# Pool-engine ordering in the window-attention key and query preparation (zeroed key halves, duplicated query halves)

A Trainium2 kernel in raw Bass, reviewed for correctness before it was run.

## The reference

~~~python
import math
import jax, jax.numpy as jnp
from jax import lax
import numpy as np
D_MODEL = 1024
BATCH = 1
SEQ = 512
DEPTH = 2
N_A = DEPTH // 2
N_B = DEPTH - N_A
PLE_DIM = 256
N_HEADS = 16
HEAD_DIM = 64
ROPE_DIM = 32
QK_DIM = HEAD_DIM + ROPE_DIM
Q_LORA = 384
KV_LORA = 256
MIX_WIDTH = N_HEADS * HEAD_DIM
MLA_IN = Q_LORA + KV_LORA + ROPE_DIM + MIX_WIDTH
SB_IN = 2 * MIX_WIDTH
ROPE_THETA = 10000.0
Q_BLOCK = 128
EPS = 1e-6
def rmsnorm(x, g):
    xf = x.astype(jnp.float32)
    y = xf * lax.rsqrt(jnp.mean(xf * xf, axis=-1, keepdims=True) + EPS)
    return (y * g.astype(jnp.float32)).astype(x.dtype)
def rope(x, pos):
    half = ROPE_DIM // 2
    inv = 1.0 / (ROPE_THETA ** (jnp.arange(half, dtype=jnp.float32) / half))
    ang = pos.astype(jnp.float32)[..., None] * inv
    cos = jnp.cos(ang)[:, :, None, :]
    sin = jnp.sin(ang)[:, :, None, :]
    x1 = x[..., :half].astype(jnp.float32)
    x2 = x[..., half:].astype(jnp.float32)
    out = jnp.concatenate([x1 * cos - x2 * sin, x2 * cos + x1 * sin], axis=-1)
    return out.astype(x.dtype)
def _blocks(q):
    B, H, S, d = q.shape
    nb = S // Q_BLOCK
    return q.reshape(B, H, nb, Q_BLOCK, d).transpose(2, 0, 1, 3, 4), nb
def _unblocks(o):
    nb, B, H, qb, d = o.shape
    return o.transpose(1, 2, 0, 3, 4).reshape(B, H, nb * qb, d)
def causal_softmax_attention(q, k, v):
    S = q.shape[2]
    qb, nb = _blocks(q)
    s_idx = jnp.arange(S)
    scale = QK_DIM ** -0.5
    def one(args):
        qi, bi = args
        t_idx = bi * Q_BLOCK + jnp.arange(Q_BLOCK)
        logits = jnp.einsum('bhqd,bhkd->bhqk', qi, k,
                            preferred_element_type=jnp.float32) * scale
        mask = s_idx[None, :] <= t_idx[:, None]
        w = jax.nn.softmax(jnp.where(mask, logits, -jnp.inf), axis=-1)
        return jnp.einsum('bhqk,bhkd->bhqd', w.astype(v.dtype), v)
    return _unblocks(lax.map(one, (qb, jnp.arange(nb))))
def stick_breaking_attention(q, k, v):
    S = q.shape[2]
    qb, nb = _blocks(q)
    s_idx = jnp.arange(S)
    scale = HEAD_DIM ** -0.5
    def one(args):
        qi, bi = args
        t_idx = bi * Q_BLOCK + jnp.arange(Q_BLOCK)
        z = jnp.einsum('bhqd,bhkd->bhqk', qi, k,
                       preferred_element_type=jnp.float32) * scale
        mask = s_idx[None, :] < t_idx[:, None]
        log_beta = jax.nn.log_sigmoid(z)
        log_one_minus = jnp.where(mask, jax.nn.log_sigmoid(-z), 0.0)
        tail = lax.cumsum(log_one_minus, axis=log_one_minus.ndim - 1,
                          reverse=True) - log_one_minus
        a = jnp.where(mask, jnp.exp(log_beta + tail), 0.0)
        return jnp.einsum('bhqk,bhkd->bhqd', a.astype(v.dtype), v)
    return _unblocks(lax.map(one, (qb, jnp.arange(nb))))
def mla_layer(x, positions, ln_g, w_in, q_norm_g, kv_norm_g, w_q_up, w_kv_up,
              q_head_g, k_head_g, w_out):
    B, S, _ = x.shape
    h = rmsnorm(x, ln_g)
    proj = h @ w_in
    c_q, c_kv, k_rope, gate = jnp.split(
        proj, [Q_LORA, Q_LORA + KV_LORA, Q_LORA + KV_LORA + ROPE_DIM], axis=-1)
    q = (rmsnorm(c_q, q_norm_g) @ w_q_up).reshape(B, S, N_HEADS, QK_DIM)
    kv = (rmsnorm(c_kv, kv_norm_g) @ w_kv_up).reshape(B, S, N_HEADS, 2 * HEAD_DIM)
    k_nope, v = kv[..., :HEAD_DIM], kv[..., HEAD_DIM:]
    k = jnp.concatenate(
        [k_nope, jnp.broadcast_to(k_rope[:, :, None, :], (B, S, N_HEADS, ROPE_DIM))], axis=-1)
    q = rmsnorm(q, q_head_g)
    k = rmsnorm(k, k_head_g)
    q = jnp.concatenate([q[..., :HEAD_DIM], rope(q[..., HEAD_DIM:], positions)], axis=-1)
    k = jnp.concatenate([k[..., :HEAD_DIM], rope(k[..., HEAD_DIM:], positions)], axis=-1)
    o = causal_softmax_attention(q.transpose(0, 2, 1, 3), k.transpose(0, 2, 1, 3),
                                 v.transpose(0, 2, 1, 3))
    o = o.transpose(0, 2, 1, 3).reshape(B, S, MIX_WIDTH) * jax.nn.silu(gate)
    return x + o @ w_out
def sb_layer(x, k_sh, v_sh, ln_g, w_in, w_out):
    B, S, _ = x.shape
    h = rmsnorm(x, ln_g)
    q, gate = jnp.split(h @ w_in, [MIX_WIDTH], axis=-1)
    q = q.reshape(B, S, N_HEADS, HEAD_DIM).transpose(0, 2, 1, 3)
    o = stick_breaking_attention(q, k_sh, v_sh)
    o = o.transpose(0, 2, 1, 3).reshape(B, S, MIX_WIDTH) * jax.nn.silu(gate)
    return x + o @ w_out
def first_inputs(seed: int = 0) -> dict:
    key = jax.random.key(seed)
    ks = jax.random.split(key, 24)
    def w(k, shape, fan_in):
        return jax.random.normal(k, shape, jnp.float32) * (fan_in ** -0.5)
    def gain(k, shape):
        return 1.0 + 0.02 * jax.random.normal(k, shape, jnp.float32)
    x = jax.random.normal(ks[0], (BATCH, SEQ, D_MODEL), jnp.float32)
    p = jax.random.normal(ks[1], (DEPTH, BATCH, SEQ, PLE_DIM), jnp.float32)
    offs = jax.random.randint(ks[2], (BATCH, 1), 0, 1024, dtype=jnp.int32)
    positions = offs + jnp.arange(SEQ, dtype=jnp.int32)[None, :]
    return {
        "x": x,
        "p": p,
        "positions": positions,
        "mla_ln_g": gain(ks[3], (N_A, D_MODEL)),
        "mla_w_in": w(ks[4], (N_A, D_MODEL, MLA_IN), D_MODEL),
        "mla_q_norm_g": gain(ks[5], (N_A, Q_LORA)),
        "mla_kv_norm_g": gain(ks[6], (N_A, KV_LORA)),
        "mla_w_q_up": w(ks[7], (N_A, Q_LORA, N_HEADS * QK_DIM), Q_LORA),
        "mla_w_kv_up": w(ks[8], (N_A, KV_LORA, N_HEADS * 2 * HEAD_DIM), KV_LORA),
        "mla_q_head_g": gain(ks[9], (N_A, QK_DIM)),
        "mla_k_head_g": gain(ks[10], (N_A, QK_DIM)),
        "mla_w_out": w(ks[11], (N_A, MIX_WIDTH, D_MODEL), MIX_WIDTH),
        "kv_ln_g": gain(ks[12], (D_MODEL,)),
        "w_kv_shared": w(ks[13], (D_MODEL, 2 * MIX_WIDTH), D_MODEL),
        "sb_ln_g": gain(ks[14], (N_B, D_MODEL)),
        "sb_w_in": w(ks[15], (N_B, D_MODEL, SB_IN), D_MODEL),
        "sb_w_out": w(ks[16], (N_B, MIX_WIDTH, D_MODEL), MIX_WIDTH),
        "ple_w_proj": w(ks[17], (DEPTH, PLE_DIM, D_MODEL), PLE_DIM),
        "ple_w_gate": w(ks[18], (DEPTH, D_MODEL, D_MODEL), D_MODEL),
    }
def first_block(x, p, positions, mla_ln_g, mla_w_in, mla_q_norm_g, mla_kv_norm_g,
              mla_w_q_up, mla_w_kv_up, mla_q_head_g, mla_k_head_g, mla_w_out,
              kv_ln_g, w_kv_shared, sb_ln_g, sb_w_in, sb_w_out,
              ple_w_proj, ple_w_gate):
    B, S, _ = x.shape
    k_sh = v_sh = None
    for i in range(DEPTH):
        if i < N_A:
            x = mla_layer(x, positions, mla_ln_g[i], mla_w_in[i], mla_q_norm_g[i],
                          mla_kv_norm_g[i], mla_w_q_up[i], mla_w_kv_up[i],
                          mla_q_head_g[i], mla_k_head_g[i], mla_w_out[i])
        else:
            j = i - N_A
            x = sb_layer(x, k_sh, v_sh, sb_ln_g[j], sb_w_in[j], sb_w_out[j])
        x = x + jax.nn.sigmoid(x @ ple_w_gate[i]) * (p[i] @ ple_w_proj[i])
        if i == N_A - 1:
            kv = rmsnorm(x, kv_ln_g) @ w_kv_shared
            k_sh = kv[..., :MIX_WIDTH].reshape(B, S, N_HEADS, HEAD_DIM).transpose(0, 2, 1, 3)
            v_sh = kv[..., MIX_WIDTH:].reshape(B, S, N_HEADS, HEAD_DIM).transpose(0, 2, 1, 3)
    return x
N_A_LAYERS = DEPTH // 2
N_B_LAYERS = DEPTH - N_A_LAYERS
CHUNK = 128
A_EXPAND = 2
A_WIDTH = A_EXPAND * D_MODEL
A_GROUPS = 16
A_GROUP_DIM = A_WIDTH // A_GROUPS
N_Q_HEADS = D_MODEL // HEAD_DIM
N_KV_HEADS = max(1, N_Q_HEADS // 8)
Q_PER_KV = N_Q_HEADS // N_KV_HEADS
B_WIDTH = N_Q_HEADS * HEAD_DIM
KV_WIDTH = N_KV_HEADS * HEAD_DIM
WINDOW = 128
EPS_2 = 1e-5
def rms_norm(x, g):
    xf = x.astype(jnp.float32)
    y = xf * lax.rsqrt(jnp.mean(xf * xf, axis=-1, keepdims=True) + EPS_2) * g.astype(jnp.float32)
    return y.astype(x.dtype)
def layer_norm(x, g, b):
    xf = x.astype(jnp.float32)
    mu = jnp.mean(xf, axis=-1, keepdims=True)
    xc = xf - mu
    var = jnp.mean(xc * xc, axis=-1, keepdims=True)
    y = xc * lax.rsqrt(var + EPS_2) * g.astype(jnp.float32) + b.astype(jnp.float32)
    return y.astype(x.dtype)
def rotary(x, pos):
    dh = x.shape[-1]
    inv_freq = ROPE_THETA ** (-jnp.arange(0, dh, 2, dtype=jnp.float32) / dh)
    ang = pos[:, None] * inv_freq[None, :]
    cos = jnp.cos(ang)[None, :, None, :].astype(x.dtype)
    sin = jnp.sin(ang)[None, :, None, :].astype(x.dtype)
    x1, x2 = jnp.split(x, 2, axis=-1)
    return jnp.concatenate([x1 * cos - x2 * sin, x2 * cos + x1 * sin], axis=-1)
def band(t):
    b, s, h, d = t.shape
    blk = t.reshape(b, s // CHUNK, CHUNK, h, d)
    prev = jnp.concatenate([jnp.zeros_like(blk[:, :1]), blk[:, :-1]], axis=1)
    return jnp.concatenate([prev, blk], axis=2)
def gmlp_mixer(h, w_in, ln_g, ln_b, ws, bs, w_out):
    b, s, _ = h.shape
    nc = s // CHUNK
    z = h @ w_in
    u, v, g = jnp.split(z, 3, axis=-1)
    v = layer_norm(v, ln_g, ln_b)
    v = v.reshape(b, nc, CHUNK, A_GROUPS, A_GROUP_DIM)
    causal = jnp.tril(jnp.ones((CHUNK, CHUNK), dtype=bool))
    wsm = jnp.where(causal[None], ws, jnp.zeros_like(ws)).astype(v.dtype)
    sv = jnp.einsum('gts,bcsgd->bctgd', wsm, v) + bs.T[:, :, None].astype(v.dtype)
    sv = sv.reshape(b, s, A_WIDTH)
    y = u * sv * jax.nn.silu(g)
    return y @ w_out
def swa_mixer(h, k_band, v_band, pos, w_in, b_q, sinks, w_out):
    b, s, _ = h.shape
    nb = s // CHUNK
    z = h @ w_in
    q, g = jnp.split(z, 2, axis=-1)
    q = (q + b_q).reshape(b, s, N_Q_HEADS, HEAD_DIM)
    q = rotary(q, pos).reshape(b, nb, CHUNK, N_KV_HEADS, Q_PER_KV, HEAD_DIM)
    scores = jnp.einsum('bnqhrd,bnkhd->bnhrqk', q, k_band).astype(jnp.float32) * (HEAD_DIM ** -0.5)
    qi = jnp.arange(CHUNK)[:, None]
    kj = jnp.arange(2 * CHUNK)[None, :]
    rel = kj - CHUNK - qi
    in_window = (rel <= 0) & (rel > -WINDOW)
    key_valid = (jnp.arange(nb)[:, None] * CHUNK + jnp.arange(2 * CHUNK)[None, :] - CHUNK) >= 0
    mask = in_window[None] & key_valid[:, None, :]
    scores = jnp.where(mask[None, :, None, None], scores, -jnp.inf)
    sink = sinks.astype(jnp.float32).reshape(N_KV_HEADS, Q_PER_KV)[None, None, :, :, None, None]
    m = jnp.maximum(jnp.max(scores, axis=-1, keepdims=True), sink)
    p = jnp.exp(scores - m)
    denom = jnp.sum(p, axis=-1, keepdims=True) + jnp.exp(sink - m)
    p = (p / denom).astype(v_band.dtype)
    o = jnp.einsum('bnhrqk,bnkhd->bnqhrd', p, v_band).reshape(b, s, B_WIDTH)
    y = o * jax.nn.silu(g)
    return y @ w_out
def second_inputs(seed: int = 0) -> dict:
    key = jax.random.key(seed)
    ks = jax.random.split(key, 20)
    f32 = jnp.float32
    nrm = lambda k, shp, sc: jax.random.normal(k, shp, f32) * sc
    return {
        "x": nrm(ks[0], (BATCH, SEQ, D_MODEL), 1.0),
        "a_norm_g": 1.0 + nrm(ks[1], (N_A_LAYERS, D_MODEL), 0.02),
        "a_w_in": nrm(ks[2], (N_A_LAYERS, D_MODEL, 3 * A_WIDTH), D_MODEL ** -0.5),
        "a_ln_g": 1.0 + nrm(ks[3], (N_A_LAYERS, A_WIDTH), 0.02),
        "a_ln_b": nrm(ks[4], (N_A_LAYERS, A_WIDTH), 0.02),
        "a_ws": nrm(ks[5], (N_A_LAYERS, A_GROUPS, CHUNK, CHUNK), 0.5 * CHUNK ** -0.5),
        "a_bs": 1.0 + nrm(ks[6], (N_A_LAYERS, A_GROUPS, CHUNK), 0.02),
        "a_w_out": nrm(ks[7], (N_A_LAYERS, A_WIDTH, D_MODEL), 0.5 * A_WIDTH ** -0.5),
        "kv_norm_g": 1.0 + nrm(ks[8], (D_MODEL,), 0.02),
        "w_kv": nrm(ks[9], (D_MODEL, 2 * KV_WIDTH), D_MODEL ** -0.5),
        "b_kv": nrm(ks[10], (2 * KV_WIDTH,), 0.02),
        "b_norm_g": 1.0 + nrm(ks[11], (N_B_LAYERS, D_MODEL), 0.02),
        "b_w_in": nrm(ks[12], (N_B_LAYERS, D_MODEL, 2 * B_WIDTH), D_MODEL ** -0.5),
        "b_bq": nrm(ks[13], (N_B_LAYERS, B_WIDTH), 0.02),
        "b_sinks": nrm(ks[14], (N_B_LAYERS, N_Q_HEADS), 1.0),
        "b_w_out": nrm(ks[15], (N_B_LAYERS, B_WIDTH, D_MODEL), B_WIDTH ** -0.5),
        "final_norm_g": 1.0 + nrm(ks[16], (D_MODEL,), 0.02),
    }
def second_block(x, a_norm_g, a_w_in, a_ln_g, a_ln_b, a_ws, a_bs, a_w_out, kv_norm_g, w_kv, b_kv,
              b_norm_g, b_w_in, b_bq, b_sinks, b_w_out, final_norm_g):
    b, s, _ = x.shape
    pos = jnp.arange(s, dtype=jnp.float32)
    h = x
    k_band = None
    v_band = None
    for l in range(DEPTH):
        if l < N_A_LAYERS:
            i = l
            h = h + gmlp_mixer(rms_norm(h, a_norm_g[i]), a_w_in[i], a_ln_g[i], a_ln_b[i],
                               a_ws[i], a_bs[i], a_w_out[i])
        else:
            if l == N_A_LAYERS:
                kv = rms_norm(h, kv_norm_g) @ w_kv + b_kv
                k, v = jnp.split(kv, 2, axis=-1)
                k = rotary(k.reshape(b, s, N_KV_HEADS, HEAD_DIM), pos)
                v = v.reshape(b, s, N_KV_HEADS, HEAD_DIM)
                k_band = band(k)
                v_band = band(v)
            i = l - N_A_LAYERS
            h = h + swa_mixer(rms_norm(h, b_norm_g[i]), k_band, v_band, pos,
                              b_w_in[i], b_bq[i], b_sinks[i], b_w_out[i])
    return rms_norm(h, final_norm_g)
def setup_inputs(seed=0):
    out = dict(first_inputs(seed))
    for name, value in second_inputs(seed + 1).items():
        if name != "x":
            out[name + "_2"] = value
    return out
def reference(
    x, p, positions, mla_ln_g, mla_w_in, mla_q_norm_g, mla_kv_norm_g, mla_w_q_up, mla_w_kv_up,
    mla_q_head_g, mla_k_head_g, mla_w_out, kv_ln_g, w_kv_shared, sb_ln_g, sb_w_in, sb_w_out,
    ple_w_proj, ple_w_gate, a_norm_g_2, a_w_in_2, a_ln_g_2, a_ln_b_2, a_ws_2, a_bs_2, a_w_out_2,
    kv_norm_g_2, w_kv_2, b_kv_2, b_norm_g_2, b_w_in_2, b_bq_2, b_sinks_2, b_w_out_2,
    final_norm_g_2,
):
    x = first_block(
        x, p, positions, mla_ln_g, mla_w_in, mla_q_norm_g, mla_kv_norm_g, mla_w_q_up,
        mla_w_kv_up, mla_q_head_g, mla_k_head_g, mla_w_out, kv_ln_g, w_kv_shared, sb_ln_g,
        sb_w_in, sb_w_out, ple_w_proj, ple_w_gate,
    )
    return second_block(
        x, a_norm_g_2, a_w_in_2, a_ln_g_2, a_ln_b_2, a_ws_2, a_bs_2, a_w_out_2, kv_norm_g_2,
        w_kv_2, b_kv_2, b_norm_g_2, b_w_in_2, b_bq_2, b_sinks_2, b_w_out_2, final_norm_g_2,
    )
_drawn_inputs = setup_inputs
def setup_inputs(seed=0):
    import zlib
    import numpy as np
    out = dict(_drawn_inputs(seed))
    spreads = {}
    factors = {'mla_ln_g': 8.0,
     'mla_q_norm_g': 8.0,
     'mla_kv_norm_g': 8.0,
     'mla_q_head_g': 8.0,
     'mla_k_head_g': 8.0,
     'kv_ln_g': 8.0,
     'sb_ln_g': 8.0,
     'a_norm_g_2': 8.0,
     'a_ln_g_2': 31.36,
     'a_ln_b_2': 28.855,
     'a_bs_2': 8.0,
     'kv_norm_g_2': 23.258,
     'b_kv_2': 19.404,
     'b_norm_g_2': 21.512,
     'b_bq_2': 8.0,
     'b_sinks_2': 182.264,
     'final_norm_g_2': 20.359}
    for name, (base, spread) in spreads.items():
        noise = np.random.default_rng([zlib.crc32(name.encode()), seed]).standard_normal(out[name].shape)
        drawn = base * np.exp(spread * noise) if base else spread * noise
        out[name] = __import__('jax').numpy.asarray(drawn.astype(out[name].dtype))
    for name, factor in factors.items():
        out[name] = (out[name] * factor).astype(out[name].dtype)
    return out
~~~

## The kernel before

This version failed with a data race:

~~~text
RaceCondition: Serialization hazard (Pool instruction with Q7 core 0 writing SBUF partitions 64-79 then Pool instruction with Q7 core 4 writing SBUF partitions 64-79): the earlier instruction is Pool instruction #267 and engine Pool is only synchronized with Pool instructions through #266 when the current instruction issues; two Q7 cores both reading, or both writing, the same 16 SBUF partitions at the same time can corrupt data and hang the Pool engine (seen on trn2 hardware). Make the Pool engine wait for the earlier instruction's completion before it issues the current one.
Earlier instruction:
I-11643 :  PL Memset wait:S[b_q_read]>=8 out=[dt.float32@k_hz0_151_set+65536:[[1024, 64], [1, 1024]]] mode=Const constant=0 
Current instruction:
I-11645 :  PL TensorTensor out=[dt.float32@bqr_154_set:[[512, 128], [1, 512]]] in=[dt.float32@bq_tok_146_set:[[4096, 128], [1024, 4], [1, 128]], dt.float32@cos2_168_set:[[256, 128], [64, 4], [0, 2], [1, 64]]] op=AluOpType.mult 
~~~

Parts that the change does not touch are left out, as marked.

~~~python
import numpy as np
from contextlib import ExitStack
import concourse.bass as bass
from concourse import mybir
F32 = mybir.dt.float32
F32R = mybir.dt.float32r
I32 = mybir.dt.int32
ALU = mybir.AluOpType
ACT = mybir.ActivationFunctionType
AX = mybir.AxisListType
P = 128
T = 512
MB = T // P
D = 1024
KD = D // P
HEADS = 16
PAIRS = HEADS // 2
HD = 64
ROPE = 32
QK = HD + ROPE
Q_LORA, KV_LORA = 384, 256
PLE = 256
GW = 2048
GROUPS = 16
KVW = 256
BIG = -float(2.0 ** 100)
PI_LOW = 3.1415925
KEY_BANK = [(0, 0), (1, 0), (2, 0), (2, 256)]
KEY_COL = [0, 512, 896, 1152]
QRY_BANK = [(2, 0), (2, 128), (1, 0), (0, 0)]
QRY_COL = [0, 128, 384, 768]
TRI = 1280
PIECES = [([(1, 512, 384), (2, 896, 384)], 512, TRI), ([(0, 0, 512)], 0, 512)]
def constants():
# ... lines 35 to 42 left out
    parts = {
        "ident": np.eye(P),
        "keep_t": (i[:, None] <= i[None, :]).astype(np.float32),
        "inv_mla": np.tile(inv_mla[None, :], (P, 1)),
# ... lines 47 to 85 left out
def build(nc, ctx, ins, out, cols):
    sems = {}
    def S(name):
        if name not in sems:
            sems[name] = ctx.enter_context(nc.semaphore(name))
# ... lines 91 to 93 left out
    ctx.enter_context(nc.sbuf_tensor("arena", [P, (nc.sbuf_usable_end - base) // 4 - 64], F32))
# ... lines 95 to 104 left out
    SG = at[0]
    sg = keep("sg", [P, KD, T])
    tmp = [keep(f"tmp{s}", [P, T]) for s in range(2)]
    SGM = at[0]
# ... lines 109 to 134 left out
    ps = [nc.alloc_psum_tensor(f"ps{b}", [P, T], F32) for b in range(8)]
# ... lines 136 to 164 left out
    KQ = k_both, q_both, q_low
# ... lines 166 to 168 left out
    KQ0 = k_both0, q_both0, q_low0
    def head_rows(s, other=False):
        return slice(HD * (s ^ other), HD * (s ^ other) + HD)
    v_pair2 = put("v_pair2", [P, MB, P], 10)
# ... lines 173 to 186 left out
    k_hl = [put(f"k_hl{s}", [P, 2, T], 48 + 4 * s, F32R) for s in range(2)]
    k_hz = [put(f"k_hz{s}", [P, 2, T], 56 + 4 * s, F32R) for s in range(2)]
    v_dup = put("v_dup", [P, 2, MB, P], 8)
    bqr = put("bqr", [P, MB, P], 12)
# ... lines 191 to 225 left out
    CQ = [(cqh[:, k, :], cql[:, k, :]) for k in range(5)]
    PT_ = [(pTh[:, k, :], pTl[:, k, :]) for k in range(2)]
    Y = [(yh[:, k, :], yl[:, k, :]) for k in range(GROUPS)]
# ... lines 229 to 238 left out
    ROUND = {"h_mla": 0, "h_kv": 1, "h_sb": 1, "h_g": 2, "h_bkv": 3, "h_bq": 3}
# ... lines 240 to 244 left out
    IQ, IL = items("latent", 0, 3), items("latent", 3, 5)
    w_in, w_sh, w_sb = ins["mla_w_in"][0], ins["w_kv_shared"], ins["sb_w_in"][0]
    w_g, w_b = ins["a_w_in_2"][0], ins["b_w_in_2"][0]
    LINEARS = [
# ... lines 249 to 285 left out
    LOOPED = ("g_g",)
# ... lines 287 to 294 left out
    GAIN = {"h_mla": 0, "h_kv": 8, "h_sb": 16, "h_g": 24, "h_bkv": 32, "h_bq": 40, "final": 48, "latent": 56, "q": 61, "k": 62}
# ... lines 296 to 304 left out
    W_SCORES, W_PROBS, W_OUT, W_Q = (4, 6), 0, 2, 3
# ... lines 306 to 334 left out
    def _(pe):
# ... lines 336 to 339 left out
        def group(L, g, i=None, before={}):
            G = L.group0 + g
# ... lines 342 to 381 left out
        def linear(name, r=None, before={}, late={}):
            L = lin[name]
# ... lines 384 to 422 left out
        def latents(first, last):
            def do():
                G = lin["q_up"].group0
# ... lines 426 to 496 left out
        G = lin["kv_up"].group0
# ... lines 498 to 535 left out
        def sb_scores(s, kq):
            kb, qb, ql = kq[0][s], kq[1][s], kq[2]
            for j in reversed(range(MB)):
# ... lines 539 to 542 left out
                pe.matmul(bank[:, c:c + n], kb[:, kk], qb[:, qq], start=j != 2, stop=False, skip_group_check=True)
                pe.matmul(bank[:, c:c + n], kb[head_rows(s), kk], ql[head_rows(s), qq], start=False, stop=False, skip_group_check=True)
                t = pe.matmul(bank[:, c:c + P], ident_r[:, :], strict_r[:, :], start=False, stop=False, skip_group_check=True)
                if j < 2:
# ... lines 547 to 576 left out
        G = lin["sb_q"].group0
# ... lines 578 to 625 left out
        G = lin["b_gate"].group0
# ... lines 627 to 639 left out
        def win_scores(h, s, e):
# ... lines 641 to 643 left out
            for n in range(MB):
# ... lines 645 to 649 left out
                pe.matmul(to, q_hi[i % 2][s][:, n * P:(n + 1) * P], k_hl[s][:, e, ks], start=n % 2 == 0, stop=False, skip_group_check=True)
                pe.matmul(to, q_lo[i % 2][:, n * P:(n + 1) * P], k_hz[s][:, e, ks], start=False, stop=False, skip_group_check=True)
                t = pe.matmul(to, ident_r[:, :], window_r[:, 2 * P - w:2 * P], start=False, stop=True, skip_group_check=True)
            t.then_inc(S("w_done"), 1)
# ... lines 654 to 701 left out
        for k in range(KD):
            pe.wait_ge(S("fin_ready"), k + 1)
            if k % 4 == 0:
                G = lin["b_out"].group0 + k // 4
# ... lines 706 to 718 left out
    def _(act):
# ... lines 720 to 974 left out
        def q_twice(pair, s, kq):
            q = qT_sb[head_rows(s), pair, :] if isinstance(pair, int) else qT_sb[head_rows(s), bass.ds(pair, 1), :]
            act.activation(kq[1][s][head_rows(s, True), :], q, ACT.Copy).then_inc(S("q_twice"), 1)
        def sb_pair(i, first=False, second_last=False, last=False):
            a, b = 2 * i, 2 * i + 1
# ... lines 980 to 1104 left out
    def _(dve):
# ... lines 1106 to 1301 left out
        G = lin["kv_up"].n - 1
# ... lines 1303 to 1515 left out
            for n in range(MB):
                a = P if n == 0 else 0
                t = dve.tensor_scalar(pw[s][:, n, a:256], pw[s][:, n, a:256], ssum_w[s][:, n:n + 1], None, ALU.mult)
            t.then_inc(S("pw_ok"), 1)
        def keys_lo():
            for e in range(2):
                dve.wait_ge(S("k2_hi"), 2 * e + 2)
                for s in range(2):
                    rows = head_rows(s, True)
                    dve.tensor_tensor(k_hl[s][rows, e, :], ps[W_SCORES[1] + e][rows, :], k_hl[1 - s][rows, e, :], ALU.subtract)\
                       .then_inc(S("k2_lo"), 1)
        def win_q_lo(i, bank=W_Q):
            dve.wait_ge(S("bq_hi"), i + 1)
            if i > 1:
                dve.wait_ge(S("w_done"), 2 * i - 2)
            dve.scalar_tensor_tensor(q_lo[i % 2][:, :], ps[bank][:, :], HD ** -0.5, q_hi[i % 2][0][:, :], ALU.mult, ALU.subtract)\
               .then_inc(S("bq_lo"), 1)
        def win_pair(i):
            a, b = 2 * i, 2 * i + 1
            win_normalize(a, 0)
            if i + 2 < PAIRS:
                win_q_lo(i + 2)
            if i < PAIRS - 1:
                win_maxima(a + 2, 0)
            if i > 0:
                o_gate(a - 1, 1, i - 1, ps[W_OUT], "ow_done", "ow_read", "o_b")
            win_normalize(b, 1)
            if i < PAIRS - 1:
                win_maxima(b + 2, 1)
            if i == 0:
                dve.wait_ge(S("sg_ready"), 24)
            o_gate(a, 0, i, ps[W_OUT], "ow_done", "ow_read", "o_b")
        def keys_and_q():
            keys_lo()
            win_q_lo(0, W_SCORES[0] + 1)
        dve.wait_ge(S("sink_in"), 16)
        linear("b_gate", normed_to(sg, 3), [nothing] * 6 + [keys_and_q, lambda: win_maxima(0, 0)], near=True)
        win_q_lo(1, W_PROBS)
        win_maxima(1, 1)
        for i in range(PAIRS):
            win_pair(i)
        split_to(lin["b_out"].load0 + 1)
        o_gate(HEADS - 1, 1, PAIRS - 1, ps[W_OUT], "ow_done", "ow_read", "o_b")
        linear("b_out", add_x(4))
        mean_square(4, 1e-5, result_bank(3, 1)[:, T - MB:T])
        for h in range(2):
            dve.wait_ge(S("fin_T"), 4 * h + 4)
            for m in (2, 3):
                dve.tensor_scalar(out_tok[:, m, h * T:(h + 1) * T], result_bank(m, h)[:, :], nrm[:, m:m + 1], None, ALU.mult)\
                   .then_inc(S("out_dve"), 1)
    @block.gpsimd
    def _(pool):
        link = Chain(pool, S("pool_chain"))
        def root(ap, n, given, count, ready):
            if given:
                pool.wait_ge(S(given), count)
            return pool.tensor_tensor(ap, ap, minus_half[:, 0:n], ALU.pow).then_inc(S(ready), 1)
        for w, name in enumerate(("mla_q_head_g", "mla_k_head_g")):
            pool.dma_start(head_g[:, w, :], ins[name][0].partition_broadcast(P)).then_inc(S("head_in"), 16)
        def extra_input(l):
            pool.dma_start(p_tok[:, :, :], ins["p"][l, 0].rearrange("(m p) c -> p m c", p=P)).then_inc(S("p_in"), 16)
        for k in range(1, KD):
            pool.wait_ge(S("sq_done"), k + 1)
            if k > 1:
                pool.wait_ge(S("acc_done"), k - 1)
            pool.tensor_tensor(acc[:, :], sq[0][:, :] if k == 1 else acc[:, :], sq[k % 2][:, :], ALU.add).then_inc(S("acc_done"), 1)
        pool.wait_ge(S("half_set"), 1)
        root(nrm, MB, "nrm_in", 1, "nrm_ok")
        def chunk(t, k):
            return t[:, k, :] if isinstance(k, int) else t[:, bass.ds(k, 1), :]
        def rotate(to, src, w, s, add_sem):
            pool.tensor_tensor(to, src, rope[:, w, :, :], ALU.mult)
            pool.tensor_tensor(rope_b[s][:, :, 0:16], src[:, :, 16:32], rope[:, w + 1, :, 0:16], ALU.mult)
            link(pool.tensor_tensor(rope_b[s][:, :, 16:32], src[:, :, 0:16], rope[:, w + 1, :, 16:32], ALU.mult))
            pool.tensor_tensor(to, to, rope_b[s][:, :, :], ALU.add).then_inc(S(add_sem), 1)
        pool.wait_ge(S("tables_ok"), 1)
        pool.wait_ge(S("mla_cq_read"), 8)
        rotate(rope[:, 4, :, :], proj[:, :, Q_LORA + KV_LORA:672], 2, 0, "kr_ok")
        extra_input(0)
        root(lat_ss, 2 * MB, "lat_in", 1, "lat_ok")
        def head_root(ss, name, g):
            root(ss[:, 4 * g:4 * g + 4, :].rearrange("p h m -> p (h m)"), 4 * MB, name + "_in", g + 1, name + "_ok")
        for g in range(4):
            head_root(q_ss, "q_ss", g)
        head_root(k_ss, "k_ss", 0)
        pool.wait_ge(S("kr_ok"), 1)
        pool.wait_ge(S("k_ss_ok"), 1)
        def mla_head(h, s, first=False):
            if not first:
                pool.wait_ge(S("kT_done"), h - 1)
            one = isinstance(h, int)
            q = q_tok[:, :, h * QK:(h + 1) * QK] if one else q_tok[:, :, bass.ds(h * QK, QK)]
            k = kv_tok[:, :, h, 0:HD] if one else kv_tok[:, :, bass.ds(h, 1), 0:HD]
            r = k_ss[:, h, :] if one else k_ss[:, bass.ds(h, 1), :]
            r = r.rearrange("p (m o) -> p m o", o=1) if one else r.rearrange("p o m -> p m o")
            pool.tensor_copy(q_ring[s][:, :, 0:HD], q[:, :, 0:HD])
            rotate(q_ring[s][:, :, HD:QK], q[:, :, HD:QK], 0, s, "qk_ring")
            pool.tensor_tensor(k_ring[s][:, :, 0:HD], k, r.to_broadcast([P, MB, HD]), ALU.mult)
            pool.tensor_tensor(k_ring[s][:, :, HD:QK], rope[:, 4, :, :], r.to_broadcast([P, MB, ROPE]), ALU.mult)\
                .then_inc(S("qk_ring"), 1)
        for s in range(2):
            mla_head(s, s, first=True)
        head_root(k_ss, "k_ss", 1)
        for s in range(2):
            mla_head(2 + s, s)
        for g in range(2, 4):
            head_root(k_ss, "k_ss", g)
        pool.wait_ge(S("k_ss_ok"), 4)
        with pool.Fori(2, PAIRS) as i:
            link.begin(i, 2, 2)
            for s in range(2):
                mla_head(2 * i + s, s)
        link.end(PAIRS - 2)
        root(nrm, MB, "nrm_in", 2, "nrm_ok")
        pool.wait_ge(S("x_new"), 16)
        def kq_parts(pair, s, kq):
            kb, qb, ql = kq[0][s], kq[1][s], kq[2]
            def of_pair(t, cs=slice(0, T)):
                return t[head_rows(s), pair, cs] if isinstance(pair, int) else t[head_rows(s), bass.ds(pair, 1), cs]
            for t, h in ((kT_sh, kb), (qT_sb, qb)):
                last = pool.tensor_copy(h[head_rows(s), :], of_pair(t))
            link(last)
            for t, h, l in ((kT_sh, kb, kb[head_rows(s, True), :]), (qT_sb, qb, ql[head_rows(s), :])):
                for c in (T // 2, 0):
                    cs = slice(c, c + T // 2)
                    last = pool.tensor_tensor(l[:, cs], of_pair(t, cs), h[head_rows(s), cs], ALU.subtract)
            last.then_inc(S("kq_ok"), 1)
        pool.wait_ge(S("sh_k_read"), 8)
        pool.wait_ge(S("sb_q_read"), 4)
        for s in range(2):
            kq_parts(0, s, KQ0)
        pool.wait_ge(S("ring_used"), end_load("sb_q"))
        for s in range(2):
            kq_parts(1, s, KQ)
        pool.wait_ge(S("z_done"), 4)
        extra_input(1)
        with pool.Fori(2, PAIRS) as i:
            link.begin(i, 2, 2)
            for s in range(2):
                pool.wait_ge(S("z_done"), 4 * i + (2 * s - 2))
                kq_parts(i, s, KQ)
        link.end(PAIRS - 2)
        pool.wait_ge(S("kq_ok"), HEADS)
        pool.wait_ge(S("q_twice"), HEADS)
        pool.dma_start(ws_tok[:, :, :], ins["a_ws_2"][0].rearrange("g t s -> t g s")).then_inc(S("ws_in"), 16)
        pool.wait_ge(S("o2_read"), HEADS)
        pool.dma_start(ln_g[:, :], ins["a_ln_g_2"][0].partition_broadcast(P)).then_inc(S("ln_in"), 16)
        pool.dma_start(ln_b[:, :], ins["a_ln_b_2"][0].partition_broadcast(P)).then_inc(S("ln_in"), 16)
        root(nrm, MB, "nrm_in", 3, "nrm_ok")
        pool.wait_ge(S("ws_T"), 4)
        pool.dma_start(bs_all[:, :, :].rearrange("p g t -> p (g t)"), ins["a_bs_2"][0].rearrange("g t -> (g t)").partition_broadcast(P))\
            .then_inc(S("bs_in"), 16)
        root(bn_rs, MB, "bn_in", 1, "bn_ok")
        pool.wait_ge(S("ln_in"), 32)
        for m in range(MB):
            pool.wait_ge(S("v_n"), m + 1)
            v = v_g[:, :, m, :]
            pool.tensor_tensor(v, v, ln_g[:, :].rearrange("p (g d) -> p g d", g=GROUPS), ALU.mult).then_inc(S("v_done"), 1)
            pool.wait_ge(S("v_done"), 2 * m + 1)
            pool.tensor_tensor(v, v, ln_b[:, :].rearrange("p (g d) -> p g d", g=GROUPS), ALU.add).then_inc(S("v_done"), 1)
        pool.wait_ge(S("sv_free"), 4 + GROUPS)
        pool.dma_start(bkv_all[:, :], ins["b_kv_2"].partition_broadcast(P)).then_inc(S("rows2_in"), 16)
        pool.wait_ge(S("sgm_free"), 2 + GROUPS)
        pool.dma_start(bq_all[:, :], ins["b_bq_2"][0].partition_broadcast(P)).then_inc(S("rows2_in"), 16)
        pool.dma_start(sink[:, :], ins["b_sinks_2"][0].partition_broadcast(P)).then_inc(S("sink_in"), 16)
        for t, name in ((cos2, "cos2"), (sin2, "sin2")):
            pool.dma_start(t[:, :, :].rearrange("p m d -> p (m d)"), ins["consts"][:, cols[name][0]:cols[name][1]])\
                .then_inc(S("rot_in"), 16)
        root(nrm, MB, "nrm_in", 4, "nrm_ok")
        def rotate_pair(src):
            r = bqr[:, :, :].rearrange("p m (e d) -> p m e d", e=2)
            t = bq_t[:, :, :].rearrange("p m (e d) -> p m e d", e=2)
            def table(x, a, b):
                return x[:, :, a:b].unsqueeze(2).to_broadcast([P, MB, 2, b - a])
            pool.tensor_tensor(r, src, table(cos2, 0, HD), ALU.mult)
            pool.tensor_tensor(t[:, :, :, 0:32], src[:, :, :, 32:HD], table(sin2, 0, 32), ALU.mult)
            link(pool.tensor_tensor(t[:, :, :, 32:HD], src[:, :, :, 0:32], table(sin2, 32, HD), ALU.mult))
            return r, t
        pool.wait_ge(S("rot_in"), 32)
        pool.wait_ge(S("b_kv_read"), 4)
        r, t = rotate_pair(bkv_tok[:, :, 0:P].rearrange("p m (e d) -> p m e d", e=2))
        for half in range(2):
            pool.tensor_tensor(k_dup[:, :, :, half * HD:(half + 1) * HD], r, t, ALU.add).then_inc(S("kv_dup"), 1)
        for half in range(2):
            pool.tensor_copy(v_dup[:, :, :, half * HD:(half + 1) * HD].rearrange("p e m d -> p m e d"),
                             bkv_tok[:, :, P:KVW].rearrange("p m (e d) -> p m e d", e=2))\
                .then_inc(S("kv_dup"), 1)
        pool.wait_ge(S("kv_dup"), 4)
        pool.wait_ge(S("b_q_read"), 8)
        def win_rotate(i):
            if i > 0:
                pool.wait_ge(S("bqT_done"), i)
            r, t = rotate_pair(bq_tok[:, :, i * P:(i + 1) * P].rearrange("p m (e d) -> p m e d", e=2))
            pool.tensor_tensor(bqr[:, :, :], bqr[:, :, :], bq_t[:, :, :], ALU.add).then_inc(S("bq_ok"), 1)
        def win_q_twice(i):
            both = q_hi[i % 2]
            pool.wait_ge(S("bq_hi"), i + 1)
            if i > 1:
                pool.wait_ge(S("w_done"), 2 * i - 2)
            for s in range(2):
                last = pool.tensor_copy(both[1][head_rows(s), :], both[0][head_rows(1), :])
            pool.wait_ge(S("bq_lo"), i + 1)
            link(last)
            pool.tensor_copy(both[0][head_rows(1), :], both[0][head_rows(0), :]).then_inc(S("bq_dup"), 1)
        def win_o_lo(i):
            pool.wait_ge(S("act_hi"), i + (first_item["o_b"] + 1))
            pool.tensor_tensor(chunk(a0l, i), tmp[0][:, :], chunk(a0h, i), ALU.subtract).then_inc(S("act_lo"), 1)
        for s in range(2):
            zero = pool.memset(k_hz[s][head_rows(s, True), :, :].bitcast(F32), 0.0)
        win_rotate(0)
        for s in range(2):
            pool.wait_ge(S("k2_hi"), 4)
            pool.tensor_copy(k_hz[s][head_rows(s), :, :], k_hl[s][head_rows(s), :, :]).then_inc(S("k2_z"), 1)
        for i in range(2):
            win_q_twice(i)
            win_rotate(i + 1)
        for i in range(PAIRS):
            if i > 0:
                win_o_lo(i - 1)
            if i + 2 < PAIRS:
                win_q_twice(i + 2)
            if i + 3 < PAIRS:
                win_rotate(i + 3)
        win_o_lo(PAIRS - 1)
        root(nrm, MB, "nrm_in", 5, "nrm_ok")
_INS = ["x", "p", "positions", "mla_w_in", "mla_w_q_up", "mla_w_kv_up", "mla_q_head_g", "mla_k_head_g", "mla_w_out", "w_kv_shared",
        "sb_w_in", "sb_w_out", "ple_w_proj", "ple_w_gate", "a_w_in_2", "a_ln_g_2", "a_ln_b_2", "a_ws_2", "a_bs_2", "a_w_out_2",
        "w_kv_2", "b_kv_2", "b_w_in_2", "b_bq_2", "b_sinks_2", "b_w_out_2"]
_GAINS = ["mla_ln_g", "kv_ln_g", "sb_ln_g", "a_norm_g_2", "kv_norm_g_2", "b_norm_g_2", "final_norm_g_2", "mla_q_norm_g", "mla_kv_norm_g"]
def kernel(**inputs):
    import concourse.bacc as bacc
    from concourse.bass_utils import run_bass_kernel_spmd
    nc = bacc.Bacc("TRN2", target_bir_lowering=False, num_devices=1)
    consts, cols = constants()
    arrays = {name: np.ascontiguousarray(inputs[name]) for name in _INS}
    gains = [np.reshape(inputs[name], -1) for name in _GAINS]
    for name in ("mla_q_head_g", "mla_k_head_g"):
        gains += [np.reshape(inputs[name], -1)[:HD], np.ones(P - HD, inputs[name].dtype)]
    gains.append(np.ones(64 * P - sum(g.size for g in gains), gains[0].dtype))
    arrays["gains"] = np.concatenate(gains).reshape(64, P)
    arrays["consts"] = consts
    ins = {name: nc.dram_tensor(f"in_{name}", a.shape, mybir.dt.from_np(a.dtype), kind="ExternalInput").ap() for name, a in arrays.items()}
    out = nc.dram_tensor("out", (1, T, D), F32, kind="ExternalOutput").ap()
    program(nc, ins, out, cols)
    r = run_bass_kernel_spmd(nc, [{f"in_{name}": a for name, a in arrays.items()}], core_ids=[0])
    return r.results[0]["out"]
~~~

## The change

The window-attention stage has the Pool engine zero half of each `k_hz` tile and spread query halves over both partition halves of `q_hi`, between full-width rotary multiplies. The race detector reported that a 64-partition memset and the following 128-partition multiply use different Q7 cores on the same partitions. The change passes each memset, and each of the two first copies in `win_q_twice`, through the `link` chain. Pool then waits for each one's completion before it issues the next instruction.

~~~diff
--- before.py
+++ after.py
@@ -1712,17 +1712,16 @@
             pool.wait_ge(S("bq_hi"), i + 1)
             if i > 1:
                 pool.wait_ge(S("w_done"), 2 * i - 2)
             for s in range(2):
-                last = pool.tensor_copy(both[1][head_rows(s), :], both[0][head_rows(1), :])
+                link(pool.tensor_copy(both[1][head_rows(s), :], both[0][head_rows(1), :]))
             pool.wait_ge(S("bq_lo"), i + 1)
-            link(last)
             pool.tensor_copy(both[0][head_rows(1), :], both[0][head_rows(0), :]).then_inc(S("bq_dup"), 1)
         def win_o_lo(i):
             pool.wait_ge(S("act_hi"), i + (first_item["o_b"] + 1))
             pool.tensor_tensor(chunk(a0l, i), tmp[0][:, :], chunk(a0h, i), ALU.subtract).then_inc(S("act_lo"), 1)
         for s in range(2):
-            zero = pool.memset(k_hz[s][head_rows(s, True), :, :].bitcast(F32), 0.0)
+            link(pool.memset(k_hz[s][head_rows(s, True), :, :].bitcast(F32), 0.0))
         win_rotate(0)
         for s in range(2):
             pool.wait_ge(S("k2_hi"), 4)
             pool.tensor_copy(k_hz[s][head_rows(s), :, :], k_hl[s][head_rows(s), :, :]).then_inc(S("k2_z"), 1)
~~~

## The check

The check is the build for the chip, then a run in the instruction-level simulator with its race detector on. The run must end, and the outputs must be finite and agree with the reference within bounds. The ways it can end:

A. it passes
B. a data race: two accesses to the same memory (SBUF, PSUM or DRAM) that nothing orders, a PSUM bank conflict among them
C. a semaphore race: a wait that different increments can meet, or an increment or clear that is not ordered with a wait and can change what the wait sees
D. deadlock or hang: instructions wait on each other for ever, whether the build finds the cycle, the simulator stops, or the run times out
E. NaN or inf turns up in an output or on the way
F. wrong values: finite, but they differ from the reference by more than the check allows
G. a read of memory that was never written or still holds another tile's data, or an access out of bounds
H. the build refuses the kernel: no space, an operand or instruction that the hardware rules do not allow, or a check of the builder such as low-precision accumulation
I. the chip stops the program with an error

## The review, before the run

**The rule at stake.** The Trainium skill's "GPSIMD Engine Reference" says consecutive Pool instructions are no barrier between the eight Q7 cores. The tool message gives the core assignment that the detector uses. A 64-partition instruction starting at partition 64 puts core 0 on partitions 64-79, while a 128-partition instruction puts core 4 there. Every switch between an instruction on rows 64-127 and a full-width one therefore needs a wait, in either direction. Each switch is checked below.

**Into the memsets.** `pool.wait_ge(S("kv_dup"), 4)` covers the four full-width adds and copies before them. Safe.

**Memsets to `win_rotate(0)`.** Both memsets are now linked, so the reported pair (#267 and the first multiply) is ordered. Closed.

**`win_rotate(0)` to the `k_hz` copies.** The full-width add carries only `.then_inc(S("bq_ok"), 1)`. The copy for `s = 1` runs on rows 64-127, so core 0 writes where core 4 wrote. Between them stands only `pool.wait_ge(S("k2_hi"), 4)`. That semaphore concerns keys, which depend on `kv_dup` rather than on `bq_ok`. Unless the hidden PE and ACT lines place the pair-0 query transpose before it, this pair is unordered. Doubtful.

**Inside `win_q_twice`.** All three copies cover 64 partitions, so cores 0-3 serve each of them. The first two read `both[0][head_rows(1), :]`. The third overwrites those rows after both links and after `bq_lo`. Safe. `bq_hi >= i + 1` also follows from `win_rotate(i)` through `bq_ok` and the transpose, so `win_rotate(0)` to `win_q_twice(0)` and `win_rotate(1)` to `win_q_twice(1)` are ordered.

**`win_q_twice(i)` to `win_rotate(i + 1)`.** This place deserves the least trust.
- The last copy is `pool.tensor_copy(both[0][head_rows(1), :], both[0][head_rows(0), :]).then_inc(S("bq_dup"), 1)`. Its output is rows 64-127, so core 0 writes 64-79. No visible Pool line waits for `bq_dup`, and this copy is not linked.
- The next Pool instruction is the first multiply of `rotate_pair`, which writes all 128 partitions of `bqr`, so core 4 writes 64-79.
- The only wait between them is `pool.wait_ge(S("bqT_done"), i)`. With `i = 0` in the loop, `win_rotate(1)` waits for `bqT_done >= 1`.
- That is the transpose of pair 0. It precedes `bq_hi = 1`, which Pool had already waited for before the copies, so the wait adds no order after the copy.
- The `link` in `rotate_pair` stands on its third multiply, too late for the first.

This is the same hazard as the one reported, with a copy in place of the memset. It recurs at `win_rotate(2)` and at later trips.

**`win_o_lo(i - 1)` to `win_q_twice(i + 2)`.** The full-width subtract increments `act_lo`. The next half-width copy waits on `bq_hi` and `w_done`, and neither visibly follows that subtract. At `i = 1`, `bq_hi >= 4` follows from `win_rotate(3)`, which was issued before `win_o_lo(0)`. Core 4 and core 0 may both read partitions 64-79. Also doubtful.

**Semaphore counts.** The new links are in Python loops outside any `Fori`, so the `link.begin(i, 2, 2)` counts are untouched. Two memset links are added, and each `win_q_twice` goes from one link to two. No linked instruction carries another `then_inc`. `k2_z` and `bq_dup` still get 2 and 8 increments. Safe.

**Deadlock.** `link` waits only on an instruction already issued. `bq_hi` and `bq_lo` do not need anything that Pool issues after those waits. Safe.

**Values, shapes, dtypes.** Operands and program order are unchanged. The memset still goes through `.bitcast(F32)`, and the copies write the same rows. No new uninitialised read and no new build rule.

**Earlier mixing.** The half-width `kq_parts` phase ends with `pool.wait_ge(S("kq_ok"), HEADS)` before full-width work, and the earlier version ran past it.

The links close the reported pair, but the half-width copy at the end of `win_q_twice` is left without one.

A 3%, B 93%, C 1%, D 1%, E 0%, F 1%, G 0%, H 1%, I 0%.

Forecast: B

## The result

The version failed with a data race.

~~~text
RaceCondition: Serialization hazard (Pool instruction with Q7 core 4 reading SBUF partitions 64-79 then Pool instruction with Q7 core 0 reading SBUF partitions 64-79): the earlier instruction is Pool instruction #272 and engine Pool is only synchronized with Pool instructions through #271 when the current instruction issues; two Q7 cores both reading, or both writing, the same 16 SBUF partitions at the same time can corrupt data and hang the Pool engine (seen on trn2 hardware). Make the Pool engine wait for the earlier instruction's completion before it issues the current one.
Earlier instruction:
I-11651 :  PL TensorTensor wait:S[pool_chain]>=37 out=[dt.float32@bqr_154_set:[[512, 128], [1, 512]]] in=[dt.float32@bqr_154_set:[[512, 128], [1, 512]], dt.float32@bq_t_155_set:[[512, 128], [1, 512]]] op=AluOpType.add  update:S[bq_ok]++1
Current instruction:
I-11655 :  PL TensorCopy wait:S[k2_hi]>=4 out=[dt.float32r@k_hz1_152_set+65536:[[1024, 64], [1, 1024]]] in=[dt.float32r@k_hl1_150_set+65536:[[1024, 64], [1, 1024]]]  update:S[k2_z]++1
~~~

## The repair

A later version passed the same check. Against the failing version:

~~~diff
--- before.py
+++ after.py
@@ -1703,34 +1703,39 @@
         pool.wait_ge(S("kv_dup"), 4)
         pool.wait_ge(S("b_q_read"), 8)
         def win_rotate(i):
             if i > 0:
                 pool.wait_ge(S("bqT_done"), i)
             r, t = rotate_pair(bq_tok[:, :, i * P:(i + 1) * P].rearrange("p m (e d) -> p m e d", e=2))
             pool.tensor_tensor(bqr[:, :, :], bqr[:, :, :], bq_t[:, :, :], ALU.add).then_inc(S("bq_ok"), 1)
         def win_q_twice(i):
             both = q_hi[i % 2]
+            pool.wait_ge(S("bq_ok"), i + 1)
             pool.wait_ge(S("bq_hi"), i + 1)
             if i > 1:
                 pool.wait_ge(S("w_done"), 2 * i - 2)
             for s in range(2):
                 link(pool.tensor_copy(both[1][head_rows(s), :], both[0][head_rows(1), :]))
             pool.wait_ge(S("bq_lo"), i + 1)
             pool.tensor_copy(both[0][head_rows(1), :], both[0][head_rows(0), :]).then_inc(S("bq_dup"), 1)
+            pool.wait_ge(S("bq_dup"), i + 1)
         def win_o_lo(i):
             pool.wait_ge(S("act_hi"), i + (first_item["o_b"] + 1))
             pool.tensor_tensor(chunk(a0l, i), tmp[0][:, :], chunk(a0h, i), ALU.subtract).then_inc(S("act_lo"), 1)
+            pool.wait_ge(S("act_lo"), i + (first_item["o_b"] + 1))
         for s in range(2):
             link(pool.memset(k_hz[s][head_rows(s, True), :, :].bitcast(F32), 0.0))
         win_rotate(0)
+        pool.wait_ge(S("bq_ok"), 1)
+        pool.wait_ge(S("k2_hi"), 4)
         for s in range(2):
-            pool.wait_ge(S("k2_hi"), 4)
             pool.tensor_copy(k_hz[s][head_rows(s), :, :], k_hl[s][head_rows(s), :, :]).then_inc(S("k2_z"), 1)
+            pool.wait_ge(S("k2_z"), s + 1)
         for i in range(2):
             win_q_twice(i)
             win_rotate(i + 1)
         for i in range(PAIRS):
             if i > 0:
                 win_o_lo(i - 1)
             if i + 2 < PAIRS:
                 win_q_twice(i + 2)
             if i + 3 < PAIRS:
~~~

## Which parts matter

Each of these was run through the same check:

- the repair without its part at lines 1712 to 1712 (from `pool.wait_ge(S("bq_hi"), i + 1)`) of the failing version: passed the check
- only the part of the repair at lines 1725 to 1728 (from `for s in range(2):`) of the failing version: failed with a data race ("RaceCondition: Serialization hazard (Pool instruction with Q7 core 0 writing SBUF partitions 64-79 then Pool instruction with Q7 core 4 writing SBUF partitions 64-79): the earlier instruction is Pool instruction #277 and engine Pool is only synchronized with Pool instructions through #276 when the current instruction issues; two Q7 cores both reading, or both writing, the same 16 SBUF partitions at the same time can corrupt data and hang the Pool engine (seen on trn2 hardware). Make the Pool engine wait for the earlier instruction's completion before it ")
- the repair without its part at lines 1719 to 1719 (from `def win_o_lo(i):`) of the failing version: failed with a data race ("RaceCondition: Serialization hazard (Pool instruction with Q7 core 0 writing SBUF partitions 64-79 then Pool instruction with Q7 core 4 writing SBUF partitions 64-79): the earlier instruction is Pool instruction #277 and engine Pool is only synchronized with Pool instructions through #276 when the current instruction issues; two Q7 cores both reading, or both writing, the same 16 SBUF partitions at the same time can corrupt data and hang the Pool engine (seen on trn2 hardware). Make the Pool engine wait for the earlier instruction's completion before it ")
- only the part of the repair at lines 1712 to 1712 (from `pool.wait_ge(S("bq_hi"), i + 1)`) of the failing version: failed with a data race, as before
- only the part of the repair at lines 1719 to 1719 (from `def win_o_lo(i):`) of the failing version: failed with a data race, as before
- only the part of the repair at lines 1722 to 1722 (from `for s in range(2):`) of the failing version: failed with a data race, as before

## Why

**The fault.** The printed messages show which Q7 core serves which partitions. In a 64-partition Pool instruction that starts at partition 64, core 0 serves partitions 64-79. In a 128-partition instruction, core 4 serves them. A switch between the two kinds therefore needs Pool to wait for the earlier instruction. The change added that wait at one switch, after the memsets, and left others without one.

**The count.** The earlier message names #267 as the memset of `k_hz0` at `+65536`, that is, trip `s = 0`.
- The second memset is #268.
- The three multiplies of `rotate_pair` in `win_rotate(0)` are #269 to #271.
- The add that follows is #272, and it carries `.then_inc(S("bq_ok"), 1)`.
- `link` stands on the third multiply, which gives the "synchronized ... through #271" of the message.

The `k_hz` copy for `s = 0` uses rows 0-63, where core 0 serves 0-15 in both kinds, so it does not clash. The copy for `s = 1` reads `k_hl1` from row 64, so core 0 reads 64-79 where core 4 may still be reading `bqr` for the add. Besides the copy #273, only `pool.wait_ge(S("k2_hi"), 4)` stands between them, and the detector found that it does not imply the end of #272. Nothing visible on Pool waits for `bq_ok`. The two instructions share no data; the clash is over partitions.

**A second fault behind the first.** With only the part at lines 1725-1728, the check fails at #277. The count continues with the two `k_hz` copies, #273 and #274, and the two linked copies of `win_q_twice(0)`, #275 and #276. Its unlinked last copy, to `both[0][head_rows(1), :]`, is #277. Core 0 writes 64-79 there, and the first multiply of `win_rotate(1)` follows with core 4 writing them. The wait `bqT_done >= 1` in between does not cover the copy.

**The repair.**
- Lines 1725-1728: `pool.wait_ge(S("bq_ok"), 1)` makes Pool wait for #272 itself. This part alone moves the failure on to #277. The same part moves the `k2_hi` wait out of the loop and adds `pool.wait_ge(S("k2_z"), s + 1)`. Neither was run apart from it. By the code, the moved wait asks for the same count as before.
- Line 1719: `pool.wait_ge(S("bq_dup"), i + 1)` after the last copy makes Pool wait for #277 and for its later counterparts. Without this part the check fails at #277. Alone it leaves the first failure in place, since that comes earlier in Pool's order.
- Line 1712: the `bq_ok` wait inside `win_q_twice` is not needed for the check when the other parts are present. The repair without it passed. The existing `bq_hi` wait, or another wait, already orders those instructions.
- Line 1722: the `act_lo` wait after the subtract of `win_o_lo`. Alone it leaves the first failure in place. The repair without it is not run, so the evidence does not settle whether it is needed. It stands at another switch from a full-width to a half-width instruction.

The `bq_dup` wait at line 1719 and the `bq_ok` wait at lines 1725-1728 cure the two faults seen rather than silence the check. Each stops Pool until the semaphore raised by the earlier instruction's own completion has reached its count, which is what the message asks for.

**Left open.** The repair without lines 1725-1728 is not run. By program order it should fail as before, because the other parts add waits only after #274. The linking of both first copies in `win_q_twice`, against only the last of them, was not tested on its own.

## On a chip

Harm on the chip is possible: the tool message says that two cores both reading or both writing the same 16 partitions at the same time can corrupt data and hang the Pool engine, "seen on trn2 hardware". This rests on that message; the skill page on GPSIMD describes a stale read after another core's write, and the two reported pairs share no data. Whether this kernel would meet it in a given run depends on timing and is not shown.

## The review in hindsight

The review was right, letter included. The step that decided it was to test switches between a half-width and a full-width Pool instruction, in both directions, beyond the reported pair. It did not list the last copy of `win_q_twice(7)` before `win_o_lo(5)`, which is one more such switch.

It named the place that failed first: "The copy for `s = 1` runs on rows 64-127, so core 0 writes where core 4 wrote. Between them stands only `pool.wait_ge(S("k2_hi"), 4)`." It left that place as doubtful because lines of other engines are not printed, which is fair. The message reports the reads, and the writes overlap in the same way.

It gave the least trust to the last copy of `win_q_twice` before the next `win_rotate`. That was not the first failure, but two partial runs stop there, at #277, so it is a real second fault.

Its claim that `bq_hi` already orders `win_rotate` before `win_q_twice` agrees with the run that passed without the extra `bq_ok` wait. Its third suspicion, `win_o_lo` before `win_q_twice`, is neither confirmed nor cleared, since the repair without the `act_lo` wait is not run.

## What to carry to other kernels

When a Pool race is mended at one pair, list every place where Pool instructions, adjacent or not (#272 and #274 here have #273 between them), change start partition or width, in both directions, and look for a wait on the earlier instruction's own completion. Do this even where the two share no data: both reported pairs here touch different tensors. A wait on another engine's semaphore counts only if that count cannot be reached before the earlier Pool instruction ends: here `bq_hi` sat at a switch where the repair passed without the added `bq_ok` wait, while `k2_hi` and `bqT_done` did not suffice. Each message printed here reports one hazard, and a second one showed once the first was mended, so a cleared message does not show that its neighbours are safe.
